# A change to a kernel

A Trainium2 kernel in Tile. Each change is traced through the code before it is run; then its result is given, and at the end why.

## The inputs

From the reference program:

~~~python
D_MODEL = 1024
BATCH = 1
SEQ = 512
DEPTH = 1
D_RNN = 1280
RNN_BLOCKS = 10
RNN_BW = D_RNN // RNN_BLOCKS
CONV_W = 4
LRU_C = 8.0
N_HEADS = 8
HEAD_DIM = 128
D_ATT = N_HEADS * HEAD_DIM
KV_RANK = 256
IDX_HEADS = 8
IDX_DIM = 64
TOPK_MAX = 256
Q_BLOCK = 128
IDX_SCALE = IDX_DIM ** -0.5 * IDX_HEADS ** -0.5
ATT_SCALE = HEAD_DIM ** -0.5
N_GROUPS = 4
EXP_PER_GROUP = 8
N_EXPERTS = N_GROUPS * EXP_PER_GROUP
TOP_K_INNER = 2
D_EXPERT = 512
MOE_BLOCK = 128
N_BRANCH = 2
EPS = 1e-6
SPLITS = (D_RNN, D_RNN, D_ATT, KV_RANK, IDX_HEADS * IDX_DIM, IDX_DIM, IDX_HEADS, N_BRANCH * D_MODEL)
D_IN = sum(SPLITS)
DEPTH_2 = 2
GRID_W = 64
NA_HEADS = 8
NA_HEAD_DIM = 64
NA_WIDTH = NA_HEADS * NA_HEAD_DIM
NA_WIN_ROWS = 8
NA_WIN_COLS = 16
NA_COL_BLOCK = NA_WIN_COLS
NA_KEY_COL_BLOCK = 2 * NA_WIN_COLS
DIFF_HEADS = 4
DIFF_HEAD_DIM = 64
DIFF_QK_WIDTH = DIFF_HEADS * 2 * DIFF_HEAD_DIM
DIFF_V_WIDTH = DIFF_HEADS * 2 * DIFF_HEAD_DIM
MLA_HEADS = 8
MLA_NOPE_DIM = 64
MLA_V_DIM = 64
def setup_inputs(seed=0):
    out = dict(first_inputs(seed))
    for name, value in second_inputs(seed + 1).items():
        if name != "x":
            out[name + "_2"] = value
    return out
def setup_inputs(seed=0):
    import zlib
    import numpy as np
    out = dict(_drawn_inputs(seed))
    spreads = {}
    factors = {'b_mod': 3.206,
     'norm1_g': 5.235,
     'conv_b': 6.79,
     'b_rg_a': 8.0,
     'b_rg_x': 8.0,
     'kv_norm_g': 8.0,
     'norm2_g': 7.306,
     'b_group': 7.373,
     'b_expert': 8.0,
     'final_g': 5.48,
     'b_gate_2': 8.0,
     'na_rpb_2': 8.0,
     'diff_lambda_2': 6.224,
     'diff_subln_g_2': 8.0,
     'mla_q_norm_g_2': 8.0,
     'mla_kv_norm_g_2': 8.0,
     'w_mla_qb_2': 5.013,
     'w_mla_kvb_2': 2.988}
    for name, (base, spread) in spreads.items():
        noise = np.random.default_rng([zlib.crc32(name.encode()), seed]).standard_normal(out[name].shape)
        drawn = base * np.exp(spread * noise) if base else spread * noise
        out[name] = __import__('jax').numpy.asarray(drawn.astype(out[name].dtype))
    for name, factor in factors.items():
        out[name] = (out[name] * factor).astype(out[name].dtype)
    return out
~~~

## The kernel

This version passes the check below. Parts that the changes do not touch are left out, as marked.

~~~python
import math
from contextlib import ExitStack
import numpy as np
import concourse.bass as bass
import concourse.tile as tile
from concourse import mybir
from concourse.bass import ds
F32 = mybir.dt.float32
F32R = mybir.dt.float32r
BF16 = mybir.dt.bfloat16
I32 = mybir.dt.int32
AF = mybir.ActivationFunctionType
OP = mybir.AluOpType
AX = mybir.AxisListType.X
PSUM = bass.MemoryType.PSUM
DRAM = bass.MemoryType.DRAM
# ... lines 17 to 22 left out
def constants():
# ... lines 24 to 37 left out
    for name, rot in (("rope8", 16), ("rope16", 32)):
# ... lines 39 to 41 left out
        cs = np.stack([np.cos(ang), np.sin(ang)], 0).astype(np.float32)
        c[name] = np.ascontiguousarray(cs.transpose(2, 0, 1, 3))
    m = np.zeros((128, 4, 32), np.float32)
    for n in range(4):
        ks = min(max(16 * n - 8, 0), 32)
        for q in range(128):
            qc = 16 * n + q // 8
            ws = min(max(qc - 8, 0), 48)
# ... lines 50 to 53 left out
def build(ctx, tc, I, out, dbg=None):
    nc = tc.nc
    V, S, G, PE = nc.vector, nc.scalar, nc.gpsimd, nc.tensor
    cp = ctx.enter_context(tc.tile_pool(name="cp", bufs=1))
    sb = ctx.enter_context(tc.tile_pool(name="sb", bufs=1))
    pp = ctx.enter_context(tc.tile_pool(name="pp", bufs=1, space=PSUM))
    dr = ctx.enter_context(tc.tile_pool(name="dr", bufs=1, space=DRAM))
    load = nc.sync.dma_start
    NB = dict(PG=24, PT=6, SG=5, SA=7, LO=4, RAW=3, WH=3, WL=3, SM=24)
    uid = [0]
    def t_(shape, dt, tag, name):
        uid[0] += 1
        return sb.tile(shape, dt, tag=tag, bufs=NB[tag], name=f"{name}_{uid[0]}")
    def pg(name, dt=F32R, shape=(128, 2, 512)):
        return t_(list(shape), dt, "PG", name)
    def pt_(name, dt=F32R, shape=(128, 2, 512)):
        return t_(list(shape), dt, "PT", name)
    def weave(*streams):
        live = [[g, n, 0] for g, n in streams]
# ... lines 73 to 96 left out
    def sa(name, w=512, dt=F32):
        return t_([128, w], dt, "SA", name)
    def sm(name, w, dt=F32):
        return t_([128, w], dt, "SM", name)
# ... lines 101 to 103 left out
    def trp(name):
        return mmp(name, "tr")
    def const(name, shape, dt=F32):
        return cp.tile(list(shape), dt, name=name)
    def f(ap):
        return ap.bitcast(F32)
    def split(hi, lo, src, eng=None):
        S.copy(hi, src)
        (eng or V).tensor_tensor(lo, src, f(hi), OP.subtract)
# ... lines 113 to 130 left out
    def columns(specs, tag):
        rows = t_([128, 128], F32, "SG", f"rows{tag}")
# ... lines 133 to 138 left out
        ps = trp(f"rowst{tag}")
# ... lines 140 to 254 left out
    class FM:
        def __init__(self, W, xs, base, end, eng=None):
# ... lines 257 to 285 left out
        def tile(self, c0, w=128, name="fm"):
            o = self.fetch(c0)
            ps = mmp(name)
            kt = len(self.xs)
            for (k0, g), raw in zip(self.kgs, self.raws):
                hi = t_([128, g, w], F32R, "WH", "wh")
                lo = t_([128, g, w], F32R, "WL", "wl")
                split(hi, lo, raw[:, :, o:o + w], self.eng)
                xs = self.xs[k0:k0 + g]
                mmk(ps[0:w, :], [((hi[:, k], lo[:, k]), (x[:, 0], x[:, 1])) for k, x in enumerate(xs)],
                    k0 == 0, k0 + g == kt)
            return ps
    class TM:
        def __init__(self, kt, W, c0, n, name="tm", lead=0, tail=0):
# ... lines 300 to 314 left out
        def piece(self, p, page=None):
            k0, k1, g1 = p
            raw = self.fetch(k0)
# ... lines 318 to 324 left out
        def prepare(self):
            if self.first is None:
                self.first = [self.piece(p) for p in self.pieces[:self.lead]]
            return self
        def run(self, xs, evac, nxt=None):
            n, kt = self.n, self.kt
            pss = [None] * 4
            def products(i, k, g, hi, lo):
                if pss[i] is None:
                    pss[i] = mmp(f"{self.name}{i}")
                tk = slice(i * 128, (i + 1) * 128)
# ... lines 336 to 357 left out
    def dense_tm_g(xs, W, c0, n, evac, name="tm", **k):
        yield from TM(len(xs), W, c0, n, name, **k).run(xs, evac)
    def lagging(gen, later, lag=1):
        for _ in gen:
# ... lines 362 to 366 left out
        for _ in dense_tm_g(*a, **k):
# ... lines 368 to 380 left out
    for i in range(4):
        sq = t_([128, 1024], F32, "WH", "sq")
        ms = sm("ms", 1)
        S.activation(sq, xt[i], AF.Square, accum_out=ms)
        V.tensor_scalar(ms, ms, 1.0 / 1024, 1e-6, OP.mult, OP.add)
        S.activation(xt[i], xt[i], AF.Copy, scale=rsqrt(ms, 1))
# ... lines 387 to 392 left out
    def mod_weights(j):
        raws = []
        k0 = 0
        while k0 < 8:
            big = PLAN[j][k0 // 2]
            g = 4 if big else 2
            raw = t_([128, g, 2, 256], F32, "RAW" if big else "PT", "raw")
# ... lines 400 to 405 left out
    def index_weights(j):
        raw = pg("qiw", F32)
# ... lines 408 to 420 left out
        ps = trp("modc")
# ... lines 422 to 437 left out
    def index_queries(j, raw):
# ... lines 439 to 441 left out
        for m in range(4):
            cs = slice(m * 128, m * 128 + 128)
# ... lines 444 to 464 left out
        S.activation(c, ps, AF.Copy, scale=r)
# ... lines 466 to 469 left out
    ps = fm.tile(4352, 72)
# ... lines 471 to 476 left out
    ps = trp("wit")
# ... lines 478 to 555 left out
        ps = fmx.tile(128 * b)
        y = sa("xc")
        S.activation(y, ps, AF.Identity, bias=col["conv_b"][:, b:b + 1], scale=col["conv_w"][:, 30 + b:31 + b])
# ... lines 559 to 572 left out
        S.activation(t, pr, AF.Sigmoid, bias=col["b_rg_a"][:, b:b + 1])
        S.activation(gx, pi, AF.Sigmoid, bias=col["b_rg_x"][:, b:b + 1])
        G.tensor_tensor(gx, gx, y, OP.mult)
        keep.append((b, t, gx))
    def rg_decay(keep):
# ... lines 578 to 589 left out
        ys = []
# ... lines 591 to 602 left out
        ps = fmg.tile(1280 + 128 * b)
        g2 = sg("g2")
        S.activation(g2, ps, AF.Square, scale=math.sqrt(0.044715))
        V.scalar_tensor_tensor(g2, g2, 1.0, ps, OP.add, OP.mult)
        S.activation(g2, g2, AF.Tanh, scale=math.sqrt(2.0 / math.pi))
# ... lines 608 to 612 left out
    def rg_lru():
        prev = []
        for g in range(6):
# ... lines 616 to 627 left out
            if g < 5:
                prev = rg_decay(keep)
# ... lines 630 to 645 left out
    def mod_rows(m0, m1):
        for m in range(m0, m1):
            a = pt_("macc", F32, (128, 1024))
            c0 = 2048 + m * 1024
            for k in range(8):
                raw = pg("raw", F32, (128, 1024))
# ... lines 652 to 658 left out
            for hf in range(2):
                cs = slice(hf * 512, hf * 512 + 512)
# ... lines 661 to 680 left out
    for l in range(2):
        tb = sg("rpb", 64)
        G.memset(tb[0:120, :], 0.0)
        load(tb[0:120, 16:47], I["na_rpb_2"][l].rearrange("h r c -> (h r) c"))
        load(P_d[l * 7680:(l + 1) * 7680].rearrange("(a b) -> a b", b=64), tb[0:120, :])
    E_d = dr.tile([8, 16 * 512 + 64], F32, name="E_d")
    zt = sg("zt", 64)
    G.memset(zt[0:8, :], 0.0)
# ... lines 689 to 692 left out
    Bd = dr.tile([16, 128, 512], F32, name="Bd")
# ... lines 694 to 698 left out
    for l in range(2):
# ... lines 700 to 704 left out
        ls = const(f"ls{l}", [128, 2])
        V.tensor_reduce(ls, lp.rearrange("p (a b) -> p a b", a=2), AX, OP.add)
        exp_small(ls, ls, 2)
        nlam = const(f"nlam{l}", [128, 1])
# ... lines 709 to 711 left out
        sgc = const(f"sgc{l}", [128, 1])
# ... lines 713 to 716 left out
    def queries(h):
        ps = fmq.tile(2560 + 128 * h)
        p = pg("qT")
        split(p[:, 0], p[:, 1], ps)
        qT[h] = p
    def gate_b():
        for d in range(10, 16):
            gate(d)
            yield
    att = []
    kv = {}
    def latent_kv(g):
        raw = t_([128, 2, 2, 256], F32, "RAW", "raw")
        for n, nm in enumerate(("w_uk", "w_uv")):
            load(raw[:, n], I[nm][0].rearrange("(k p) h d -> p k (h d)", p=128)[:, :, g * 256:g * 256 + 256])
        hi = t_([128, 2, 2, 256], F32R, "WH", "wh")
        lo = t_([128, 2, 2, 256], F32R, "WL", "wl")
        split(hi, lo, raw)
        kps, vps = [], []
        for hh in range(2):
            ps = mmp("ak")
            ks = slice(hh * 128, (hh + 1) * 128)
            mmk(ps, [((hi[:, 0, k, ks], lo[:, 0, k, ks]), (cT[k][:, 0], cT[k][:, 1])) for k in range(2)], True, True)
            p = pg("kP")
            split(p[:, 0], p[:, 1], ps)
            kps.append(p)
        for u in range(2):
            ps = mmp("av")
            for m in range(2):
                tk = slice((2 * u + m) * 128, (2 * u + m + 1) * 128)
                mmk(ps[:, m * 256:(m + 1) * 256], [((cT[k][:, 0, tk], cT[k][:, 1, tk]), (hi[:, 1, k], lo[:, 1, k]))
                                                   for k in range(2)], True, True)
            p = pg("vP")
            split(p[:, 0], p[:, 1], ps)
# ... lines 751 to 753 left out
    def att_score(h, i):
# ... lines 755 to 763 left out
        ps = trp("as")
        tk = slice(i * 128, (i + 1) * 128)
        mm3(ps[:, 0:n], (q[:, 0, tk], q[:, 1, tk]), (kP[:, 0, 0:n], kP[:, 1, 0:n]), True, True)
        if i % 2 == 0:
            Pr["bm"] = t_([128, 2, 512], F32, "LO", "bm")
# ... lines 769 to 771 left out
        mx = sm("mx", 1)
        V.tensor_reduce(mx, bm, AX, OP.max)
        V.tensor_scalar(mx, mx, -1.0, -SHIFT, OP.mult, OP.add)
        su = sm("su", 1)
        S.activation(bm, bm, AF.Sigmoid, bias=mx, accum_out=su)
# ... lines 777 to 779 left out
    def att_out(h, j):
        n = 512 - 128 * j
        b = trp("apt")
        for i in range(j, 4):
            PE.transpose(b[:, (i - j) * 128:(i - j + 1) * 128], Pr[h, i][:, j * 128:(j + 1) * 128], ident)
        pt = pt_("pt")
        split(pt[:, 0, 0:n], pt[:, 1, 0:n], b[:, 0:n])
        return lambda: att_products(h, j, pt)
    def att_products(h, j, pt):
# ... lines 789 to 792 left out
        hd = slice((h % 2) * 128, (h % 2) * 128 + 128)
        mm3(po[:, j * 128:512], (vP[j][:, 0, hd], vP[j][:, 1, hd]), (pt[:, 0, 0:n], pt[:, 1, 0:n]), j == 0, j == 3)
        if j == 3:
            p = pg("att")
            split(p[:, 0], p[:, 1], po)
# ... lines 798 to 801 left out
    for d in range(8):
        ps = fmb.tile(128 * d)
# ... lines 804 to 808 left out
        G.tensor_tensor(v, v, a, OP.add)
        p = pg("mT")
        hi, lo = (p[:, n].rearrange("p (c r) -> p r c", r=8) for n in range(2))
        split(hi, lo, v.rearrange("p (r c) -> p r c", r=8))
        mT.append(p)
    def row(name, src):
        t = pg(name, F32, (128, 1024))
        load(t, src.partition_broadcast(128))
        return t
    g1R = row("g1R", mod_d[0])
    carved = [None, 1024]
    def carve(name, shape, dt=F32):
        n = int(np.prod(shape[1:]))
        if carved[1] + n > 1024:
            carved[0], carved[1] = carve_pages.pop(0), 0
        a = carved[0][:, carved[1]:carved[1] + n]
        carved[1] += n
        if len(shape) == 3:
            a = a.rearrange("p (a b) -> p a b", b=shape[2])
        elif len(shape) == 4:
            a = a.rearrange("p (a b c) -> p a b c", b=shape[2], c=shape[3])
        return a if dt == F32 else a.bitcast(dt)
# ... lines 831 to 840 stand in the diff
        h1.append(x)
    iota = carve("iota", [128, 128])
    load(iota, I["k_iota"])
    aid = const("aid", [128, 4, 2])
    load(aid, I["k_aid"])
    trif = sg("trif", 128)
    load(trif, I["k_tri"])
    tri = const("tri", [128, 128], BF16)
    V.tensor_copy(tri, trif)
    oneb = const("oneb", [128, 128], BF16)
    V.memset(oneb, 1.0)
    sh2R = row("sh2R", mod_d[1])
    sc2R = row("sc2R", mod_d[2])
    u2_d = dr.tile([512, 1024], F32, name="u2_d")
    wge = t_([128, 8, 36], F32, "SG", "wge")
    load(wge[:, :, 0:4], I["w_group"][0].rearrange("(k p) n -> p k n", p=128))
    load(wge[:, :, 4:36], I["w_expert"][0].rearrange("(k p) n -> p k n", p=128))
    wgh = t_([128, 8, 36], F32R, "SG", "wgh")
    wgl = t_([128, 8, 36], F32R, "SG", "wgl")
    split_sb(wgh, wgl, wge)
    bge = const("bge", [36, 1])
# ... lines 862 to 866 left out
    def ev_mix(hf):
        cs = slice(hf * 512, hf * 512 + 512)
        def ev(i, ps):
            t = sg("mixt")
            V.tensor_tensor(t, ps, g1R[:, cs], OP.mult)
            V.tensor_tensor(h1[i][hf], h1[i][hf], t, OP.add)
            sts[i] = bn_part(h1[i][hf], sts.get(i), hf, 2)
            if hf == 0:
                hss[i] = pt_("u2", F32, (128, 1024))
            G.tensor_tensor(hss[i][:, cs], h1[i][hf], sc2R[:, cs], OP.mult)
            if hf:
                modulated(i)
        return ev
    def modulated(i):
        r = rms_of(bn_done(sts[i]), 1e-6)
        u = hss[i]
        for hf in range(2):
            cs = slice(hf * 512, hf * 512 + 512)
            V.scalar_tensor_tensor(u[:, cs], u[:, cs], r, sh2R[:, cs], OP.mult, OP.add)
        later.append(lambda: logits(i, u))
    def logits(i, u):
# ... lines 888 to 890 left out
        for q in range(2):
            b = trp("u2t")
            for k in range(4):
                PE.transpose(b[:, k * 128:(k + 1) * 128], u[:, (4 * q + k) * 128:(4 * q + k + 1) * 128], ident)
            p = pt_("u2T")
            split(p[:, 0], p[:, 1], b)
            for k in range(4):
                cs = slice(k * 128, k * 128 + 128)
                ks.append(((wgh[:, 4 * q + k], wgl[:, 4 * q + k]), (p[:, 0, cs], p[:, 1, cs])))
        mmk(lg[0:36, i * 128:(i + 1) * 128], ks, True, True)
    for hf in range(2):
        lagging(dense_tm_g(mT, I["w_out"][0], hf * 512, 512, ev_mix(hf), "mix", tail=3 * hf), later, 2)
    rio = carve("rio", [128, 32])
    V.tensor_scalar(rio, iota[:, 0:32], -1.0, 32.0, OP.mult, OP.add)
    lgs = sg("lgs")
    S.activation(lgs[0:36, :], lg[0:36, :], AF.Identity, bias=bge)
    ps = trp("lgt")
    for i in range(4):
        PE.transpose(ps[:, i * 36:(i + 1) * 36], lgs[0:36, i * 128:(i + 1) * 128], ident[0:36, 0:36])
    lt = carve("lt", [128, 4, 36])
    V.tensor_copy(lt, ps[:, 0:144].rearrange("p (i n) -> p i n", n=36))
    def bc(ap, n):
        return ap.unsqueeze(2).to_broadcast([128, 4, n])
    def br(ap, n):
        return ap.unsqueeze(1).to_broadcast([128, 4, n])
    def first_max(vals, n, name, oh):
        mx = carve(name + "m", [128, 4])
        V.tensor_reduce(mx, vals, AX, OP.max)
        V.tensor_tensor(oh, vals, bc(mx, n), OP.is_equal)
# ... lines 920 to 922 left out
        V.tensor_tensor(oh, oh, bc(ix, n), OP.is_equal)
# ... lines 924 to 930 left out
    V.tensor_tensor(es.rearrange("p i (g e) -> p i g e", g=4), lt[:, :, 4:36].rearrange("p i (g e) -> p i g e", g=4),
                    pen.unsqueeze(3).to_broadcast([128, 4, 4, 8]), OP.add)
# ... lines 933 to 936 left out
    ob = const("ob", [128, 4, 32], BF16)
    V.tensor_tensor(ob, oh[:, :, 0], oh[:, :, 1], OP.add)
    ps = trp("rank")
    for i in range(4):
        for k in range(i + 1):
            PE.matmul(ps[:, i * 32:(i + 1) * 32], tri if k == i else oneb, ob[:, k], start=k == 0, stop=k == i)
    for k in range(4):
        PE.matmul(ps[:, 128:160], oneb, ob[:, k], start=k == 0, stop=k == 3)
    cnt = const("cnt", [128, 1])
    V.tensor_reduce(cnt, ps[:, 128:160], AX, OP.max)
    cnti = const("cnti", [128, 1], I32)
    V.tensor_copy(cnti, cnt)
    rank = const("rank", [128, 4, 2])
    rt = sg("rt", 256).rearrange("p (i j n) -> p i j n", i=4, j=2)
    V.tensor_tensor(rt, oh, ps[:, 0:128].rearrange("p (i n) -> p i n", n=32).unsqueeze(2).to_broadcast([128, 4, 2, 32]), OP.mult)
    V.tensor_reduce(rank, rt, AX, OP.add)
    pay = const("pay", [128, 4, 2, 32], F32R)
    payg = const("payg", [128, 4, 2, 64], F32R)
    for j in range(2):
        V.tensor_tensor(pay[:, :, j], oh[:, :, j], bc(aid[:, :, j], 32), OP.mult)
    CAP = 64
    slot_tiles = [(const(f"tok{n}", [128, w], I32), const(f"ids{n}", [128, w], I32), const(f"gts{n}", [128, w]))
                  for n, w in enumerate((16, 32))]
    def halves(dst, src, paired):
# ... lines 961 to 963 left out
        return [(dst[0:CAP], s2[0:CAP, 0]), (dst[CAP:128], s2[CAP:128, 1])]
    def slots(tiles, base, paired):
        tok, ids, gt = tiles
# ... lines 967 to 970 left out
        R = pt_("R", F32R, (128, 8, 128))
        n = CAP if paired else 128
        for o in range(0, 128, n):
            V.tensor_tensor(R[:, :, o:o + n], iota[:, 0:n].unsqueeze(1).to_broadcast([128, 8, n]),
                            rb.rearrange("p i j -> p (i j)").unsqueeze(2).to_broadcast([128, 8, n]), OP.is_equal)
        ps = trp("slots")
        for m in range(8):
            PE.matmul(ps[:, 0:32], R[:, m], pay[:, m // 2, m % 2], start=m == 0, stop=m == 7)
        a = ps[:, 0:32]
        z = sg("sz", 32)
        V.tensor_scalar(z, a, 0.0, 1000000.0, OP.is_equal, OP.mult)
        V.scalar_tensor_tensor(z, z, -1.0, a, OP.add, OP.add)
        for d, s in halves(ids, z, paired):
            V.tensor_copy(d, s)
        V.tensor_scalar(tok, ids, 1, None, OP.logical_shift_right)
        def gates():
            ps = trp("slotg")
            for m in range(8):
                PE.matmul(ps[:, 0:64], R[:, m], payg[:, m // 2, m % 2], start=m == 0, stop=m == 7)
# ... lines 990 to 994 left out
        return tok, ids, gt, gates
    tok0, ids0, gt0, gates0 = slots(slot_tiles[0], 0, True)
    ge = carve("ge", [128, 4, 4])
    V.tensor_tensor(ge, gl, bc(gm, 4), OP.subtract)
    S.activation(ge, ge, AF.Sigmoid, bias=shiftc)
# ... lines 1000 to 1010 left out
    for j in range(2):
        S.activation(gate[:, :, j], ex, AF.Sigmoid, scale=1.0 - 2 * j)
        V.tensor_tensor(gate[:, :, j], gate[:, :, j], gw, OP.mult)
    gth = const("gth", [128, 4, 2], F32R)
    gtl = const("gtl", [128, 4, 2], F32R)
# ... lines 1016 to 1020 left out
    def normalizer(gcol, bcol, gvec, bvec, dst):
        gR = row("lng", gvec)
        bR = row("lnb", bvec)
        pages = []
        def norm(i, v, mv, var, later=None):
            r, nm = ln_stat(mv, var)
            if gcol is None:
                eng = V if i == 3 else G
                for cs in (slice(0, 512), slice(512, 1024)):
                    S.activation(v[:, cs], v[:, cs], AF.Identity, bias=nm, scale=r)
                    eng.tensor_tensor(v[:, cs], v[:, cs], gR[:, cs], OP.mult)
                    eng.tensor_tensor(v[:, cs], v[:, cs], bR[:, cs], OP.add)
                    load(dst(i)[:, :, cs], v[:, cs])
                return
            S.activation(v, v, AF.Identity, bias=nm, scale=r)
            if later is None:
# ... lines 1037 to 1039 left out
        def turn(i, v):
            if not pages:
                pages.extend(pg("xT") for _ in range(8))
            tk = slice(i * 128, (i + 1) * 128)
            for q in range(2):
                b = trp("xt")
                s = sg("xs")
                for k in range(4):
                    PE.transpose(b[:, k * 128:(k + 1) * 128], v[:, (4 * q + k) * 128:(4 * q + k + 1) * 128], ident)
                for k in range(4):
                    kk, c = 4 * q + k, slice(k * 128, k * 128 + 128)
                    S.activation(s[:, c], b[:, c], AF.Identity, bias=bcol[:, kk:kk + 1], scale=gcol[:, kk:kk + 1])
                    split(pages[kk][:, 0, tk], pages[kk][:, 1, tk], s[:, c])
            G.tensor_tensor(v, v, gR, OP.mult)
            G.tensor_tensor(v, v, bR, OP.add)
            load(dst(i), v)
        return norm, pages
    def with_eps(mv, eps):
        v = sm("bvr", 1)
        V.tensor_scalar(v, mv[:, 1:2], eps, None, OP.add)
# ... lines 1060 to 1066 stand in the diff
        G.memset(x, 0.0)
# ... lines 1068 to 1082 stand in the diff
        xl = pt_("xl", F32R, (128, 8, 128))
        for q in range(2):
            b = trp("xgt")
            for k in range(4):
                PE.transpose(b[:, k * 128:(k + 1) * 128], xg[:, (4 * q + k) * 128:(4 * q + k + 1) * 128], ident)
            split(xh[:, 4 * q:4 * q + 4], xl[:, 4 * q:4 * q + 4], b.rearrange("p (k n) -> p k n", n=128))
        return xh, xl
    def expert_in(W1, W3, xh, xl):
        pss = []
# ... lines 1092 to 1098 stand in the diff
                split(hi, lo, raw)
                mmk(ps, [((xh[:, 2 * q + k], xl[:, 2 * q + k]), (hi[:, k], lo[:, k])) for k in range(2)],
# ... lines 1101 to 1107 stand in the diff
        hp = pt_("hp")
# ... lines 1109 to 1115 stand in the diff
            split(hi, lo, raw)
            for m in range(2):
# ... lines 1118 to 1128 stand in the diff
        xT = pt_("xx", F32, (128, 8, 128))
        cols = xg.rearrange("p (a j) -> p j a", j=8)
        for q in range(2):
            b = trp("xgt")
            for k in range(4):
                PE.transpose(b[:, k * 128:(k + 1) * 128], cols[:, 4 * q + k], ident)
            (V.tensor_copy if q else S.copy)(xT[:, 4 * q:4 * q + 4].rearrange("p k n -> p (k n)"), b)
        return xT
    def both(ps, lhs, rhs, start, stop):
# ... lines 1138 to 1144 stand in the diff
            ps = mmp("e1")
            for q in range(4):
                ws = []
                for h in range(2):
                    raw = t_([128, 2, 512], F32, ("PG", "PG", "WH", "WL")[q], "w13")
                    load(raw, W[h][:, 2 * q:2 * q + 2])
# ... lines 1151 to 1159 stand in the diff
            PE.transpose(b[:, k * 128:(k + 1) * 128], cols[:, k], ident)
# ... lines 1161 to 1203 stand in the diff
        with tc.If(most > base):
            tok, ids, gt, gates = slots(slot_tiles[1], base, False)
            gates()
# ... lines 1207 to 1224 stand in the diff
        V.tensor_scalar(mx, mx, -scale, -SHIFT, OP.mult, OP.add)
        su = sm("su", 1)
        S.activation(dst, ps, AF.Sigmoid, bias=mx, scale=scale, accum_out=su)
        V.reciprocal(su, su)
        return su
    def p_transposed(Ps, j, name):
        b = trp(name)
        for i in range(4):
            PE.transpose(b[:, i * 128:(i + 1) * 128], Ps[i][:, j * 128:(j + 1) * 128], ident)
        p = pt_("pt")
        split(p[:, 0], p[:, 1], b)
        return p
    def rope_rows(t, sl, half, tab, nh, i0, ni):
        x1 = t[:, :, :, sl:sl + half]
        x2 = t[:, :, :, sl + half:sl + 2 * half]
        cs = tab[:, 0, i0:i0 + ni].unsqueeze(2).to_broadcast([128, ni, nh, half])
        sn = tab[:, 1, i0:i0 + ni].unsqueeze(2).to_broadcast([128, ni, nh, half])
# ... lines 1242 to 1245 left out
        V.tensor_tensor(x1, x1, cs, OP.mult)
        V.tensor_tensor(x1, x1, tmp[0], OP.subtract)
        V.tensor_tensor(x2, x2, cs, OP.mult)
        V.tensor_tensor(x2, x2, tmp[1], OP.add)
    def layer(l, xT, nav_tm, x_in, x_mid, x_out):
        w_in2 = I["w_in_2"][l]
        m_d = dr.tile([8, 128, 512], F32, name=f"m_d{l}")
        t_d = dr.tile([24, 128, 512], F32, name=f"t_d{l}")
        fq = FM(w_in2, xT, 0, 512)
        fk = FM(w_in2, xT, 512, 1024)
# ... lines 1256 to 1262 left out
        def ev_nav(i, ps):
            p = pg("nav")
            split(p[:, 0], p[:, 1], ps)
            nav[i * 128] = p
        for _ in nav_tm.run(xT, ev_nav):
            pass
        for o in (64, 192, 320):
            p = pg("nav")
# ... lines 1271 to 1275 left out
        def na_score(u, _):
            h, n2 = u // 2, u % 2
            if n2 == 0:
                if h % 2 == 0:
                    na_qk(h // 2)
                nP["bt"] = sa("nab")
# ... lines 1282 to 1284 left out
            ps = trp("nas")
            ps3 = ps.rearrange("p (n r c) -> p n r c", n=2, r=8)
            s = sa("nasm")
            s3 = s.rearrange("p (n r c) -> p n r c", n=2, r=8)
            for m in range(2):
                n = 2 * n2 + m
                ks = min(max(16 * n - 8, 0), 32)
                tk = slice(n * 128, n * 128 + 128)
                mm_stacked(ps3[:, m], q, kv[:, :, ks:ks + 32], h % 2, tk)
                off = (16, 8, 8, 0)[n]
                bv = bt.rearrange("p (r c) -> p r c", c=64)[:, :, off:off + 32]
                G.tensor_tensor(s3[:, m], bv, colmask[:, n].unsqueeze(1).to_broadcast([128, 8, 32]), OP.add)
            V.scalar_tensor_tensor(s, ps, 0.125, s, OP.mult, OP.add)
            mx = sm("mx2", 2)
            V.tensor_reduce(mx, s.rearrange("p (n k) -> p n k", n=2), AX, OP.max)
            V.tensor_scalar(mx, mx, -1.0, -SHIFT, OP.mult, OP.add)
            su = sm("su2", 2)
            for m in range(2):
                S.activation(s[:, m * 256:(m + 1) * 256], s[:, m * 256:(m + 1) * 256], AF.Sigmoid,
                             bias=mx[:, m:m + 1], accum_out=su[:, m:m + 1])
            V.reciprocal(su, su)
            P = sa("naP")
# ... lines 1307 to 1310 left out
        def na_av(u, _):
            b = trp("napt")
            for c in range(4):
                PE.transpose(b[:, c * 128:(c + 1) * 128], nP[u][:, c * 128:(c + 1) * 128], ident)
            pt = pt_("napt")
            split(pt[:, 0], pt[:, 1], b)
            return lambda: na_products(u, pt)
        def na_products(u, pt):
            h, n2 = u // 2, u % 2
            hc = slice(h * 64, h * 64 + 64)
# ... lines 1321 to 1330 left out
            if n2:
                if h % 2 == 0:
                    nP["of"] = sa("naof")
                of = nP["of"]
                S.copy(of[64 * (h % 2):64 * (h % 2) + 64], po[0:64])
                if h % 2:
                    p = pg("na_out")
                    split_sb(p[:, 0], p[:, 1], of)
                    na_out.append(p)
        fgs = [FM(w_in2, xT, 3744 + 1024 * b, 3744 + 1024 * (b + 1)) for b in range(3)]
# ... lines 1341 to 1346 left out
        def gates(b, dst, ds_=range(8)):
            for d in ds_:
                load(t_d[dst + d], gate(b, d))
                yield
        def branch(b, xs, src, mT=None):
            fb = FM(I["w_branch_2"][l, b], xs, 0, 1024)
            for d in range(8):
# ... lines 1354 to 1357 left out
                if b:
                    m = sg("ml")
                    load(m, m_d[d])
                    G.tensor_tensor(th, m, th, OP.add)
                if mT is None:
                    load(m_d[d], th)
                else:
                    p = pg("mT2")
                    split(p[:, 0], p[:, 1], th)
                    mT.append(p)
                yield
# ... lines 1369 to 1393 left out
        def df_score(h, i):
            q, kk = qk[0][h], qk[1][h]
            tk = slice(i * 128, (i + 1) * 128)
# ... lines 1397 to 1412 left out
        def df_products(h, j, pt):
# ... lines 1414 to 1418 left out
            if j == 3:
                sq = sa("dfsq")
# ... lines 1421 to 1449 left out
        def mla_project_kv(filler):
# ... lines 1451 to 1465 left out
            for i in range(4):
                PE.transpose(b[0:32, i * 128:(i + 1) * 128], krt[:, i * 32:(i + 1) * 32], ident)
            krf = sg("krf")
            S.copy(krf[64:96], b[0:32])
            krP = pg("krP")
            split_sb(krP[64:96, 0], krP[64:96, 1], krf[64:96])
            lat["krP"] = krP
            yield
        def mla_kv():
# ... lines 1475 to 1477 left out
            for tt in (1, 0):
                raw = t_([128, 2, 8, 64], F32, "RAW", "raw")
                for k in range(2):
                    load(raw[:, k], wkv[:, k, tt])
                hi = t_([128, 2, 512], F32R, "WH", "wh")
                lo = t_([128, 2, 512], F32R, "WL", "wl")
                split(hi, lo, raw.rearrange("p k h d -> p k (h d)"))
                for i in range(4):
                    ps = mmp("mkv")
                    tk = slice(i * 128, (i + 1) * 128)
                    for k in range(2):
                        if tt:
                            mm3(ps, (ckT[k][:, 0, tk], ckT[k][:, 1, tk]), (hi[:, k], lo[:, k]), k == 0, k == 1)
                        else:
                            mm3(ps, (hi[:, k, tk], lo[:, k, tk]), (ckT[k][:, 0], ckT[k][:, 1]), k == 0, k == 1)
                    if tt:
                        p = pg("mv", shape=(128, 8, 2, 64))
                        split(p[:, :, 0], p[:, :, 1], ps.rearrange("p (h d) -> p h d", d=64))
                        lat["mv"].append(p)
                    else:
                        p = pg("kf")
                        split(p[:, 0], p[:, 1], ps)
                        lat["kf"].append(p)
                yield
        def mla_q(hg):
            qbs = [pg("qb", F32, (128, 2, 384)) for _ in range(2)]
# ... lines 1504 to 1506 left out
            yield from dense_tm_g(lat["cqT"], I["w_mla_qb_2"][l], hg * 384, 384, ev_qb, "qb")
# ... lines 1508 to 1510 left out
            yield
        mla_out = []
        mP = {}
        def mla_qk(h):
            krP, kf4, qb = lat["krP"], lat["kf"], lat["qb", h // 4]
            b = trp("qbt")
            for j in range(4):
                PE.transpose(b[0:96, j * 128:(j + 1) * 128], qb[j][:, (h % 4) * 96:(h % 4 + 1) * 96], ident)
            q = pt_("mq")
            split(q[0:96, 0], q[0:96, 1], b[0:96])
            kk = pt_("mk")
# ... lines 1522 to 1524 left out
        def mla_score(h, i):
# ... lines 1526 to 1530 left out
            tk = slice(i * 128, (i + 1) * 128)
            ps = mmp("ms")
            mm3(ps, (q[0:96, 0, tk], q[0:96, 1, tk]), (kk[0:96, 0], kk[0:96, 1]), True, True)
            if i % 2 == 0:
                mP["e"] = t_([128, 2, 512], F32, "LO", "me")
            e = mP["e"][:, i % 2]
            su = softmax_row(ps, 96.0 ** -0.5, e)
            if i % 2:
                S.activation(e, e, AF.Copy, scale=su)
# ... lines 1540 to 1545 left out
        def mla_products(h, j, pt):
# ... lines 1547 to 1549 left out
            def small():
                PE.matmul(po[0:64], mv[j][:, h, 0], pt[:, 1], start=False, stop=False)
            if j:
                small()
            PE.matmul(po, mv[j][:, h].rearrange("p s d -> p (s d)"), pt[:, 0], start=j == 0, stop=j == 3)
            if j == 0:
                small()
            if j == 3:
                if h % 2 == 0:
                    mP["of"] = sa("mof")
# ... lines 1560 to 1564 left out
                if h % 2:
                    p = pg("mla_out")
# ... lines 1567 to 1570 left out
        for _ in df_project():
            pass
# ... lines 1573 to 1576 left out
        for _ in branch(2, mla_out, 8, mT):
            pass
        def residual(xs, W, src, name, norm, nxt=None):
            vs, sts, later = [], {}, []
            for i in range(4):
                v = pg("res", F32, (128, 1024))
                load(v, src[i * 128:(i + 1) * 128, :])
                vs.append(v)
            for hf in range(2):
                cs = slice(hf * 512, hf * 512 + 512)
                def ev(i, ps, cs=cs, hf=hf):
                    v = vs[i]
                    V.scalar_tensor_tensor(v[:, cs], v[:, cs], ALPHA, ps, OP.mult, OP.add)
                    sts[i] = bn_part(v[:, cs], sts.get(i), hf, 2)
                    if hf:
                        mv = bn_done(sts[i])
                        norm(i, v, mv, with_eps(mv, 1e-5), later)
                tm = TM(len(xs), W, hf * 512, 512, name, tail=4 * hf)
                lagging(tm.run(xs, ev, nxt if hf else None), later)
            return tm.next
        norm, xT = normalizer(col["ln1_g"][:, 8 * l:8 * l + 8], col["ln1_b"][:, 8 * l:8 * l + 8], I["ln1_g_2"][l], I["ln1_b_2"][l], rows_of(x_mid))
        residual(mT, I["w_out_2"][l], x_in, "mix2", norm)
        fgt = FM(I["w_ffn_in_2"][l], xT, 0, D_FF)
        fup = FM(I["w_ffn_in_2"][l], xT, D_FF, 2 * D_FF)
        hid = []
        first = fgt.early([(fgt, 0), (fup, D_FF), (fgt, 128)])
        for j in range(22):
            pgt = first.pop(0) if j < 2 else fgt.tile(128 * j)
            s = sg("ffs")
            S.activation(s, pgt, AF.Tanh, scale=0.5)
            V.scalar_tensor_tensor(s, s, 1.0, pgt, OP.add, OP.mult)
            pup = first.pop(0) if j < 1 else fup.tile(D_FF + 128 * j)
            V.scalar_tensor_tensor(s, s, 0.5, pup, OP.mult, OP.mult)
            p = (pg if j < 16 else pt_)("hid")
            split_sb(p[:, 0], p[:, 1], s)
            hid.append(p)
        norm, xT = normalizer(*((col["ln2_g"], col["ln2_b"]) if l == 0 else (None, None)), I["ln2_g_2"][l], I["ln2_b_2"][l], x_out)
        if l == 0:
# ... lines 1615 to 1636 stand in the diff
        V.tensor_scalar(v, ms, 1e-5 / 1024, 1e-11, OP.mult, OP.add)
        V.tensor_tensor(v, v, mv[:, 1:2], OP.add)
        norm(i, a, mv, v)
    xT, nav_tm = layer(0, xT, nav_tm, xres[0], xres[1], rows_of(xres[2]))
    o4 = out.rearrange("o (r c) d -> c (o r) d", r=8)
    layer(1, xT, nav_tm, xres[2], xres[3], lambda i: o4[16 * i:16 * i + 16])
_NAMES = ['x', 'c', 'w_mod', 'b_mod', 'norm1_g', 'w_in', 'conv_w', 'conv_b', 'w_rg_a', 'b_rg_a', 'w_rg_x', 'b_rg_x',
          'lru_lambda', 'kv_norm_g', 'w_uk', 'w_uv', 'w_rnn_out', 'w_att_out', 'w_out', 'norm2_g', 'w_group', 'b_group',
          'w_expert', 'b_expert', 'moe_w1', 'moe_w3', 'moe_w2', 'final_g', 'ln_in_g_2', 'ln_in_b_2', 'w_in_2', 'b_gate_2',
          'na_rpb_2', 'diff_lambda_2', 'diff_subln_g_2', 'mla_q_norm_g_2', 'mla_kv_norm_g_2', 'w_mla_qb_2',
          'w_mla_kvb_2', 'w_branch_2', 'w_out_2', 'ln1_g_2', 'ln1_b_2', 'w_ffn_in_2', 'w_ffn_out_2', 'ln2_g_2', 'ln2_b_2']
def kernel(**inputs):
    import concourse.bacc as _bacc
    from concourse.bass_utils import run_bass_kernel_spmd as _run
    nc = _bacc.Bacc("TRN2", target_bir_lowering=False, num_devices=1, dynamic_dma_scratch_size=4096)
    arrays, aps = {}, {}
    def add(key, a):
        a = np.ascontiguousarray(a)
# ... lines 1655 to 1665 left out
~~~

## The check

Each version is built for the chip and then run in the instruction-level simulator with its race detector on. The run must end, and the outputs must be finite and agree with the reference within bounds. A version can fail by a data race, a semaphore race, a deadlock, NaN or inf, wrong values, a read of memory that it has not written, or a refusal by the build. The simulator fills memory that was never written with NaN and refuses most reads of bytes that still belong to an earlier tile. Tile gives a tile its slot at its first write; tiles of one tag take their slots in the order in which the code first writes them, while other ready work may be reordered; a deadlock over slots is found when the kernel is built.

## Change 1, to the kernel above

~~~diff
--- before.py
+++ after.py
@@ -831,10 +831,11 @@
     carve_pages = [pg("carve", F32, (128, 1024))]
     for p in carve_pages:
         G.memset(p[:, 0:1], 0.0)
-    h1 = []
+    h1, h1t = [], []
     xv = I["x"][0].rearrange("(r c) d -> c r d", r=8)
     for i in range(4):
         x = t_([128, 2, 512], F32, "LO", "h1")
+        h1t.append(x.rearrange("p t n -> p (t n)"))
         x = [x[:, hf] for hf in range(2)]
         for hf in range(2):
             load(x[hf], xv[16 * i:16 * i + 16, :, hf * 512:hf * 512 + 512])
@@ -1060,7 +1061,6 @@
         return v
     def rows_of(t):
         return lambda i: t[i * 128:(i + 1) * 128, :]
-    Y_d = dr.tile([1024, 1024], F32, name="Y_d")
     NG = 2
     xgs = [pg("xg", F32, (128, 1024)) for _ in range(NG)]
     for x in xgs:
@@ -1068,15 +1068,38 @@
     def gather(tokc, xg):
         G.indirect_dma_start(out=xg, out_offset=None, in_=u2_d[:, :],
                              in_offset=bass.IndirectOffsetOnAxis(ap=tokc, axis=0), bounds_check=511, oob_is_err=False)
-    def scatter(y, idc):
-        G.indirect_dma_start(out=Y_d[:, :], out_offset=bass.IndirectOffsetOnAxis(ap=idc, axis=0), in_=y,
-                             in_offset=None, bounds_check=1023, oob_is_err=False)
     def hidden(p1, p3):
         hd = sg("hid")
         S.activation(hd, p1, AF.Tanh, scale=0.5)
         V.scalar_tensor_tensor(hd, hd, 1.0, p1, OP.add, OP.mult)
         V.scalar_tensor_tensor(hd, hd, 0.5, p3, OP.mult, OP.mult)
         return hd
+    def token_rows(tok, out):
+        V.tensor_copy(out[:, 0], tok)
+        for i in range(1, 4):
+            V.tensor_scalar(out[:, i], out[:, 0], -128.0 * i, None, OP.add)
+    def outputs(py, gtc, rows):
+        place = sa("place", 512, F32R)
+        V.tensor_tensor(place.rearrange("p (i n) -> p i n", n=128), iota[:, 0:128].unsqueeze(1).to_broadcast([128, 4, 128]),
+                        rows.unsqueeze(2).to_broadcast([128, 4, 128]), OP.is_equal)
+        y = pt_("y", F32, (128, 1024))
+        yh = pt_("yh", F32R, (128, 1024))
+        yl = pt_("yl", F32R, (128, 1024))
+        for m in range(2):
+            cs = slice(m * 512, m * 512 + 512)
+            V.scalar_tensor_tensor(y[:, cs], py[m], gtc, g2R[:, cs], OP.mult, OP.mult)
+            split(yh[:, cs], yl[:, cs], y[:, cs])
+        def combine():
+            for i in range(4):
+                for m in range(2):
+                    cs = slice(m * 512, m * 512 + 512)
+                    ps = trp("cmb")
+                    pl = place[:, i * 128:(i + 1) * 128]
+                    PE.matmul(ps, pl, yl[:, cs], start=True, stop=False)
+                    PE.matmul(ps, pl, yh[:, cs], start=False, stop=True)
+                    V.tensor_tensor(h1[i][m], h1[i][m], ps, OP.add)
+                    yield
+        return combine()
     def tokens(tokc, xg):
         gather(tokc, xg)
         xh = pt_("xh", F32R, (128, 8, 128))
@@ -1092,7 +1115,7 @@
         for W in (W1, W3):
             ps = mmp("e1")
             for q in range(4):
-                raw = pg("w13", F32)
+                raw = t_([128, 2, 512], F32, "RAW", "w13")
                 load(raw, W[q * 256:(q + 1) * 256, :].rearrange("(k p) n -> p k n", p=128))
                 hi = t_([128, 2, 512], F32R, "WH", "wh")
                 lo = t_([128, 2, 512], F32R, "WL", "wl")
@@ -1101,7 +1124,7 @@
                     q == 0, q == 3)
             pss.append(ps)
         return hidden(*pss)
-    def expert_out(hd, W2, idc, gtc):
+    def expert_out(hd, W2):
         b = trp("hdt")
         for k in range(4):
             PE.transpose(b[:, k * 128:(k + 1) * 128], hd[:, k * 128:(k + 1) * 128], ident)
@@ -1109,7 +1132,7 @@
         split(hp[:, 0], hp[:, 1], b)
         py = [mmp("e2") for _ in range(2)]
         for k in range(4):
-            raw = pg("w2r", F32, (128, 1024))
+            raw = t_([128, 1024], F32, "RAW", "w2r")
             load(raw, W2[k * 128:(k + 1) * 128, :])
             hi = t_([128, 1024], F32R, "WH", "wh")
             lo = t_([128, 1024], F32R, "WL", "wl")
@@ -1118,11 +1141,7 @@
                 cs = slice(m * 512, m * 512 + 512)
                 ks = slice(k * 128, k * 128 + 128)
                 mm3(py[m], (hp[:, 0, ks], hp[:, 1, ks]), (hi[:, cs], lo[:, cs]), k == 0, k == 3)
-        y = pt_("y", F32, (128, 1024))
-        for m in range(2):
-            S.activation(y[:, m * 512:m * 512 + 512], py[m], AF.Copy, scale=gtc)
-        G.tensor_tensor(y, y, g2R, OP.mult)
-        scatter(y, idc)
+        return py
     def pair_tokens(j):
         xg = xgs[j % NG]
         gather(tok0[:, j:j + 1], xg)
@@ -1138,7 +1157,7 @@
         for h in range(2):
             hs = slice(CAP * h, CAP * h + CAP)
             PE.matmul(ps[hs], lhs[:, hs], rhs[h], start=start, stop=stop)
-    def pair_in(j, xT):
+    def pair_in(j, xT, beside):
         pss = []
         for nm in ("moe_w1", "moe_w3"):
             W = [I[nm][0, 2 * j + h].rearrange("(p a) n -> p a n", a=8) for h in range(2)]
@@ -1151,9 +1170,19 @@
                     ws.append(raw)
                 for k in range(2):
                     both(ps, xT[:, 2 * q + k], [w[:, k] for w in ws], q + k == 0, q + k == 4)
+                next(beside, None)
             pss.append(ps)
         return hidden(*pss)
-    def pair_out(j, hd, last):
+    def pair_loads(j):
+        W = [I["moe_w2"][0, 2 * j + h].rearrange("(p a) n -> p a n", a=4) for h in range(2)]
+        ws = []
+        for k in range(4):
+            for h in range(2):
+                raw = pg("w2r", F32, (128, 1024))
+                load(raw, W[h][:, k])
+                ws.append(raw)
+        return ws
+    def pair_out(j, hd, ws):
         b = trp("hdt")
         cols = hd.rearrange("p (a j) -> p j a", j=4)
         for k in range(4):
@@ -1161,43 +1190,15 @@
         hp = sg("hp")
         S.copy(hp, b)
         py = [mmp("e2") for _ in range(2)]
-        W = [I["moe_w2"][0, 2 * j + h].rearrange("(p a) n -> p a n", a=4) for h in range(2)]
         for k in range(4):
-            ws = []
-            for h in range(2):
-                raw = pg("w2r", F32, (128, 1024))
-                load(raw, W[h][:, k])
-                ws.append(raw)
             for m in range(2):
                 cs = slice(m * 512, m * 512 + 512)
-                both(py[m], hp[:, k * 128:k * 128 + 128], [w[:, cs] for w in ws], k == 0, k == 3)
-        y = pt_("y", F32, (128, 1024))
-        gtc = gt0[:, j:j + 1]
-        for m in range(2):
-            cs = slice(m * 512, m * 512 + 512)
-            if last:
-                V.scalar_tensor_tensor(y[:, cs], py[m], gtc, g2R[:, cs], OP.mult, OP.mult)
-            else:
-                S.activation(y[:, cs], py[m], AF.Copy, scale=gtc)
-        if not last:
-            G.tensor_tensor(y, y, g2R, OP.mult)
-        scatter(y, ids0[:, j:j + 1])
+                both(py[m], hp[:, k * 128:k * 128 + 128], [w[:, cs] for w in ws[2 * k:2 * k + 2]], k == 0, k == 3)
+        return outputs(py, gt0[:, j:j + 1], rows0[:, :, j])
     def nav_weights(l):
         return TM(8, I["w_in_2"][l], 1024, 512, "nav", lead=3)
     g2R = row("g2R", mod_d[3])
-    Yv = Y_d.rearrange("(t j) d -> t j d", j=2)
     xres = [dr.tile([512, 1024], F32, name=f"xres{n}") for n in range(4)]
-    prev = None
-    xs = pair_tokens(0)
-    for j in range(17):
-        hd = None
-        if j < 16:
-            hd = pair_in(j, xs)
-        if j < 15:
-            xs = pair_tokens(j + 1)
-        if prev is not None:
-            pair_out(j - 1, prev, j == 16)
-        prev = hd
     most = nc.values_load(cnti[0:1, 0:1], min_val=0, max_val=512,
                           skip_runtime_bounds_check_because="a count of at most 512 tokens")
     def more(base):
@@ -1207,18 +1208,42 @@
             with tc.For_i(0, 32, 1) as e:
                 tk = sm("tkc", 1, I32)
                 V.tensor_copy(tk, tok[:, ds(e, 1)])
-                ic = sm("idc", 1, I32)
-                V.tensor_copy(ic, ids[:, ds(e, 1)])
                 gc = sm("gtc", 1)
                 V.tensor_copy(gc, gt[:, ds(e, 1)])
+                rows = sm("tkr", 4).rearrange("p (i n) -> p i n", n=1)
+                token_rows(tk, rows)
                 def w(nm):
                     return I[nm][0, ds(e, 1)].rearrange("o k n -> (o k) n")
                 hd = expert_in(w("moe_w1"), w("moe_w3"), *tokens(tk, xgs[0]))
-                expert_out(hd, w("moe_w2"), ic, gc)
+                for _ in outputs(expert_out(hd, w("moe_w2")), gc, rows[:, :, 0]):
+                    pass
             if base + 128 < T:
                 more(base + 128)
+    rows0 = const("rows0", [128, 4, 16])
+    token_rows(tok0, rows0)
+    nav_tm = None
+    beside = iter(())
+    prev = None
+    xs = pair_tokens(0)
+    for j in range(17):
+        hd = None
+        if j < 16:
+            hd = pair_in(j, xs, beside)
+        if j < 15:
+            xs = pair_tokens(j + 1)
+        if prev is not None:
+            for _ in beside:
+                pass
+            ws = pair_loads(j - 1)
+            if j == 16:
+                fgR = row("fgR", I["final_g"])
+            beside = pair_out(j - 1, prev, ws)
+        prev = hd
+    for _ in beside:
+        pass
+    more(CAP)
     nav_tm = nav_weights(0)
-    more(CAP)
+    nav_tm.prepare()
     def softmax_row(ps, scale, dst, n=512):
         mx = sm("mx", 1)
         V.tensor_reduce(mx, ps, AX, OP.max)
@@ -1615,22 +1640,12 @@
             return xT, residual(hid, I["w_ffn_out_2"][l], x_mid, "ffo", norm, nxt=lambda: nav_weights(1))
         residual(hid, I["w_ffn_out_2"][l], x_mid, "ffo", norm)
     lat0 = {}
-    nav_tm.prepare()
-    ys = [[pg("yy", F32, (128, 1024)) for _ in range(2)] for _ in range(4)]
-    for i in range(4):
-        for j in range(2):
-            load(ys[i][j], Yv[128 * i:128 * i + 128, j])
-        if i == 0:
-            fgR = row("fgR", I["final_g"])
     norm, xT = normalizer(col["ln_in_g"], col["ln_in_b"], I["ln_in_g_2"], I["ln_in_b_2"], rows_of(xres[0]))
     for i in range(4):
-        y = ys[i]
-        a = y[0]
-        (G if i else V).tensor_tensor(a, a, y[1], OP.add)
-        for hf in range(2):
-            V.tensor_tensor(a[:, hf * 512:hf * 512 + 512], a[:, hf * 512:hf * 512 + 512], h1[i][hf], OP.add)
+        a = h1t[i]
         ms = sm("ssq", 1)
-        S.activation(y[1], a, AF.Square, accum_out=ms)
+        sq = pt_("sq", F32, (128, 1024))
+        S.activation(sq, a, AF.Square, accum_out=ms)
         V.tensor_tensor(a, a, fgR, OP.mult)
         mv = bn(a, 1024)
         v = sm("msq", 1)
~~~

### Trace

1. The hunks, in order.
- `h1t` keeps flat [128,1024] views of the four `LO` tiles `h1`.
- `Y_d` and `scatter` are removed.
- New `token_rows`, `outputs` and `combine`: `place` (SA, F32R), `y`, `yh`, `yl` (PT), PSUM `trp("cmb")`, adds into `h1`.
- `w13` and `w2r` in `expert_in`/`expert_out` move from PG to RAW; `expert_out` returns `py`.
- `pair_in` advances `beside` once per q; `pair_loads` issues 8 PG loads before `pair_out`.
- `more` drops `ic`, adds `rows` (SM) and combines inside `If`/`For_i`.
- The pair loop moves below `more`; `rows0` is new; `fgR` loads at j == 16; `nav_weights(0)` and `prepare()` follow `more(CAP)`.
- The final loop reads `h1t[i]` in place, with `sq` in PT.

2. Does placement match the old scatter? `tok = ids >> 1`, and `rows[:, i] = tok - 128*i`. Token 300 gives 300, 172, 44, -84, so only block 2, column 44 equals `iota`. `PE.matmul(ps, pl, yh)` computes `pl.T @ y`, so slot p lands on partition 44 of `h1[2]`, which is the row the old `Yv[128 * i:128 * i + 128, j]` delivered. The `token_rows` shapes agree: `tok0` is [128,16] against `rows0[:, 0]`, and `tk` is [128,1] against `rows[:, 0]`.

3. Empty slots: `z` is 1000000 - 1 = 999999, so `tok` = 499999, which matches no column and leaves the `place` row zero. Can zero times NaN arise? `G.memset(x, 0.0)` clears `xgs`, skipped gather rows hold zeros or earlier tokens, and the gate comes from a matmul with `R`. `y` is finite there and contributes 0. The call of `gates0` lies in left-out lines.

4. Precision: `place` is 0 or 1, and `yl` then `yh` accumulate with `start=True` and `start=False`, rebuilding `y`. Each `ps` is [128,512] fp32, one bank. The sum becomes `h1 + y0 + y1` in another order, a rounding-level change.

5. Is every `combine` drained? `pair_in` calls `next` 2 × 4 = 8 times and `combine` yields 4 × 2 = 8 times. At j=0 and j=1 `beside` is empty. `pair_out(0)` is created at j=1 and drained in `pair_in(2)`; pair 7 drains at j=9; pair 14 is created at j=15 and drained by `for _ in beside` at j=16; pair 15 by the loop that follows. All 16 pairs are added once.

6. Engines and memories. `V.scalar_tensor_tensor(y, py[m], gtc, g2R)` has one PSUM tensor input, as does `V.tensor_tensor(h1, h1, ps)`; the Trainium skill, "PSUM — Partial Sum Buffer", allows VectorE at most one. `split` reads SBUF on ScalarE and VectorE, and GpSimd touches no PSUM. The `cmb` group opens in a live tile of its own between the k-steps of `e1`, so its `start=True` clears the bits of another bank.

7. PT slots, 6, in the pair loop. At j=1: `xx` for pair 2, then `y`, `yh`, `yl` of pair 0, four live. During `pair_in(2)`, `xx`, `yh` and `yl` are read, and `y` is free after its splits. The next `xx` makes four at most, and `yh`/`yl` release with the eighth combine, traced before the next `y`. The peak stays under 6.

8. PG and PSUM in the pair loop. `pair_loads` holds 8 pages, `pair_in` 4 per matrix (q=0,1), beside `xgs` 2, `carve`, `g2R`, `fgR` and a few row pages. The old `pair_out` wrote the same 8 pages, each released by its matmuls, which depend only on `hp`. The `mmp` order is unchanged: `e1`, `e1`, `e2`, `e2`, with `e2` freed by the VectorE scale before any `combine`. `cmb` tiles are freed one by one by the add. No cycle appears.

9. PT inside `For_i`. `slots` writes `R` in the `If`, freed after `gates()`. The body writes `xh` (tag in left-out lines), `xl`, `hp`, `y`, `yh`, `yl`: six at most against `PT=6`, up from four, and `xh`, `xl` end after `expert_in`. No PT tile from the pair loop is read after `more`, and `nav_weights(0)` now comes later, so none is held across. The count fits with no spare if every tile of the body were counted at once.

10. RAW in the loop, 3 slots: 8 `w13` and 4 `w2r` per trip, each freed by `split(hi, lo, raw)`. Does an outer RAW tile stay live? The only later user is `nav_tm`, constructed after `more(CAP)`. The tiles are 4096 bytes per partition, within the 8192 of `[128, 4, 2, 256]` in `mod_weights`, so the tag does not grow. `place` is 512 × 4 = 2048 bytes, the SA default. `rows0` adds 256 bytes; the total cannot be formed from the printed lines.

11. `h1` written inside the conditional. `more` adds into `h1[i][m]`, a tile first written by its `load` long before the `If`. Tile schedules the block as a unit and tracks the tile's accesses, so the pair-loop adds precede it and the final loop follows. `g2R = row(...)` and `iota` are written before either use. With 1024 assignments over 32 experts, `most > 64` may or may not hold; the base-64 slots are placed by the same arithmetic as step 2.

12. Lifetime of `LO`, 4 slots, all held by `h1`. They now live through `norm(i, a, mv, v)`, ending in `load(dst(i), v)` to `xres[0]`. The next printed `LO` tile is `me` in `mla_score`; any such tile depends on `xT`, whose 8 pages need all four `turn` calls, and those wait on no `LO` slot. The slots release without a cycle.

13. Dtype of the final operands. `a` is an F32 view, transposed against `ident` as the F32 `yy` pages were. `S.activation(sq, a, AF.Square, accum_out=ms)` writes all of `sq` and reads `a` before `V.tensor_tensor(a, a, fgR)` overwrites it, an order Tile derives from the tile. `fgR` is bound at j == 16 in the scope of `build`.

14. Removed waits: scatter before the `yy` loads, through `Y_d`. Both ends are gone, and `Yv`, `ys`, `idc` have no remaining reader. `ids` still feeds `tok`. `nc.values_load` now stands before the pair loop, after `V.tensor_copy(cnti, cnt)` has written its source.

15. No certain fault was found. The possible ones rank as a slot deadlock in the `For_i` body (PT at six of six, RAW at three), then SBUF space from `rows0`. The riskiest new access is the add into `h1[i][m]` from `cmb` for empty slots, closed by `G.memset(x, 0.0)` and the unmatched 499999. The forecast is a pass.

Verdict before the run: it passes the check (chance of passing: 66 in 100).

### Result

The version passed the check.

## Why change 1 passed

A near version deadlocked:

~~~text
DeadlockException: Deadlock detected!
Tile rb_1783_8306 (needed by I-8305, BassTileConditionalBlock from kernel.py::1205) is waiting for a slot of tag 'SG' of pool 'sb' (bufs=5); only 1 of that tag's slots is held (by hid_1747_8195), but this control-flow block can't start until as many are free as its body uses.
If the tiles on a line above must be live at the same time, raise bufs= for their tag or give some of them another tag.
  line 1677, in kernel: with tile.TileContext(nc) as tc, ExitStack() as ctx:
~~~

From that version to this one:

~~~diff
--- before.py
+++ after.py
@@ -1238,11 +1238,11 @@
             if j == 16:
                 fgR = row("fgR", I["final_g"])
-                nav_tm = nav_weights(0)
-                more(CAP)
             beside = pair_out(j - 1, prev, ws)
         prev = hd
-    nav_tm.prepare()
     for _ in beside:
         pass
+    more(CAP)
+    nav_tm = nav_weights(0)
+    nav_tm.prepare()
     def softmax_row(ps, scale, dst, n=512):
         mx = sm("mx", 1)
~~~

The change replaces the scatter through `Y_d` with `combine`, and `pair_out` still reads `hd`, the `SG` tile `hid`, close to the conditional block in `more`. The message gives the deciding rule: a control-flow block cannot start while outer tiles that its body does not use hold so many slots of a tag that the remaining ones do not cover what the body uses.

In the near version `more(CAP)` stood inside `if j == 16:`, ahead of `beside = pair_out(j - 1, prev, ws)`. The `hid` of pair 15 had been written in `pair_in` at j=15, and its reader, the transposes in `pair_out`, came after the `If`. One of the 5 `SG` slots stayed held (`hid_1747_8195`), so 4 were free, which the message shows was too few. The block waited for `hid`, and `hid` could be released only after the block. The build gave no program.

This version calls `more(CAP)` after the loop and the final `for _ in beside: pass`, so every `hid`, `hp`, `place`, `yh` and `yl` has its last reader traced before the `If`. The passing kernel also called `more(CAP)` after the whole pair loop, which protected it. Whether `RAW`, now used in the body, would bind the same way if `prepare()` came first depends on the left-out lines of `TM` (not run).

On a chip. No chip run of this version is shown, and a pass in the simulator leaves that open.

The trace in hindsight. The forecast was right. Steps 9 and 10 came nearest, asking whether an outer `PT` or `RAW` tile stays live across `more`. No step counted `SG`, the tag the near version deadlocked on, or stated that the block needs its body's slots free at entry. Two details of the trace were false without changing its outcome. Step 9 placed the tag of `xh` in left-out lines, but the diff prints `xh = pt_("xh", F32R, (128, 8, 128))`, so the tag is `PT`, as its count assumed. Step 10 called `nav_tm` the only later user of `RAW`, but `mla_kv` also writes `RAW` tiles, after the block. Step 3 rested on the left-out `gates0` call, and steps 8 and 10 on the left-out PSUM buffer counts and `TM` fetch. The pass settles step 15's doubts on `PT`, `RAW` and SBUF space for the build. Whether `most > 64` held is not shown, so the values of the `If` body may be untested.

To carry over. When a change moves a `tc.If` or `For_i` block, or defers a reader past one, list for every tag the body uses the outer tiles written before the block and read after it that the body itself does not use, and where there are any, check that the remaining slots cover what the body uses.
